# A change to a kernel

A Trainium2 kernel in Tile for eight cores. Each change is traced through the code before it is run; then its result is given, and at the end why.

## The inputs

From the reference program:

~~~python
D_MODEL = 1024
BATCH = 1
SEQ = 256
DEPTH = 2
CTX_LEN = 256
GRID_W = 64
N_MOD = 9
D_FF = 2816
EPS = 1e-6
A_HEADS = 4
A_HEAD_DIM = 128
A_WIDTH = A_HEADS * A_HEAD_DIM
MLSTM_CHUNK = 128
CONV_W = 3
B_GROUPS = 4
B_GROUP_DIM = 128
B_WIDTH = B_GROUPS * B_GROUP_DIM
SGU_CHUNK = 128
EVEN_IN = 4 * A_WIDTH + 4 * A_HEADS + 2 * B_WIDTH
EVEN_MIX = A_WIDTH + B_WIDTH
C_HEADS = 16
C_KV_HEADS = 4
C_GROUP = C_HEADS // C_KV_HEADS
C_HEAD_DIM = 64
WINDOW = 128
ATTN_BLOCK = 128
ODD_QKV = (C_HEADS + 2 * C_KV_HEADS) * C_HEAD_DIM
ROPE_BASE = 10000.0
N_EVEN = (DEPTH + 1) // 2
N_ODD = DEPTH // 2
kernel_name = 'hybrid_mlstm_sgu_swa_dit_block'
f32 = jnp.float32
_drawn_inputs = setup_float32
def setup_float32(seed: int = 0) -> dict:
    key = jax.random.key(0)
    ks = jax.random.split(key, 20)
    D = D_MODEL
    def nrm(k, shape, scale):
        return jax.random.normal(k, shape, jnp.float32) * scale
    is_forget = jnp.array([0.0, 1.0, 0.0, 1.0], jnp.float32)[:, None]
    forget_lin = jnp.linspace(3.0, 6.0, A_HEADS, dtype=jnp.float32)[None, :]
    return {
        'x': nrm(ks[0], (BATCH, SEQ, D), 1.0),
        'c': nrm(ks[1], (BATCH, D), 1.0),
        'ctx': nrm(ks[2], (BATCH, CTX_LEN, D), 1.0),
        'c_ctx': nrm(ks[3], (D,), 1.0),
        'ada_w': nrm(ks[4], (DEPTH, D, N_MOD * D), 0.5 * D ** -0.5),
        'ada_b': nrm(ks[5], (DEPTH, N_MOD * D), 0.02),
        'ffn_w_in': nrm(ks[6], (DEPTH, 2, D, 2 * D_FF), D ** -0.5),
        'ffn_w_out': nrm(ks[7], (DEPTH, 2, D_FF, D), D_FF ** -0.5),
        'even_w_in': nrm(ks[8], (N_EVEN, D, EVEN_IN), D ** -0.5),
        'even_w_out': nrm(ks[9], (N_EVEN, EVEN_MIX, D), EVEN_MIX ** -0.5),
        'mlstm_conv': nrm(ks[10], (N_EVEN, CONV_W, 2 * A_WIDTH), CONV_W ** -0.5),
        'mlstm_gate_b': is_forget * forget_lin + nrm(ks[11], (N_EVEN, 4, A_HEADS), 0.1),
        'mlstm_norm': 1.0 + nrm(ks[12], (N_EVEN, A_HEADS, A_HEAD_DIM), 0.05),
        'sgu_norm': 1.0 + nrm(ks[13], (N_EVEN, B_WIDTH), 0.05),
        'sgu_ws': nrm(ks[14], (N_EVEN, B_GROUPS, SGU_CHUNK, SGU_CHUNK), SGU_CHUNK ** -0.5),
        'sgu_b': 1.0 + nrm(ks[15], (N_EVEN, B_GROUPS, SGU_CHUNK), 0.1),
        'odd_w_qkv': nrm(ks[16], (N_ODD, D, ODD_QKV), D ** -0.5),
        'odd_w_out': nrm(ks[17], (N_ODD, C_HEADS * C_HEAD_DIM, D), (C_HEADS * C_HEAD_DIM) ** -0.5),
        'attn_sink': nrm(ks[18], (N_ODD, C_HEADS), 0.5),
        'final_norm': 1.0 + nrm(ks[19], (D,), 0.05),
    }
def setup_float32(seed=0):
    import zlib
    import numpy as np
    out = dict(_drawn_inputs(seed))
    spreads = {}
    factors = {'mlstm_norm': 8.0, 'sgu_norm': 7.518, 'sgu_b': 3.764, 'attn_sink': 40.877}
    for name, (base, spread) in spreads.items():
        noise = np.random.default_rng([zlib.crc32(name.encode()), seed]).standard_normal(out[name].shape)
        drawn = base * np.exp(spread * noise) if base else spread * noise
        out[name] = __import__('jax').numpy.asarray(drawn.astype(out[name].dtype))
    for name, factor in factors.items():
        out[name] = (out[name] * factor).astype(out[name].dtype)
    return out
def setup_inputs():
    return {k: jnp.asarray(v).astype(jnp.bfloat16) for k, v in setup_float32(0).items()}
~~~

## The kernel

This version passes the check below. Parts that the changes do not touch are left out, as marked.

~~~python
import numpy as np
import ml_dtypes
import concourse.bass as bass
from concourse import mybir
from contextlib import ExitStack
STOP = 6
BF = mybir.dt.bfloat16
F32 = mybir.dt.float32
AF = mybir.ActivationFunctionType
ALU = mybir.AluOpType
AX = mybir.AxisListType
NEGBIG = -1e30
EPS = 1e-6
GROUP = [list(range(8))]
MW = (128, 128, 96)
ALL8 = ("core_a", "core_b", "hbm")
SYNC = 0.16
def input_shard_spec():
    return {
        "ada_w": (None, ALL8, None),
        "c": (None, ALL8),
        "c_ctx": (ALL8,),
        "ffn_w_out": (None, None, ALL8, None),
        "odd_w_out": (None, ALL8, None),
    }
def _consts():
    P = 128
    p = np.arange(P)
    R, a = p // 16, p % 16
    ident = np.eye(P)
    sel16 = (a[:, None] == np.arange(16)[None]).astype(float)
    hh, aa = np.repeat(np.arange(4), 16), np.tile(np.arange(16), 4)
# ... lines 33 to 40 left out
    def eps_rows(n):
        v = np.float32(EPS * n)
        hi = np.float32(ml_dtypes.bfloat16(v))
        out = np.zeros((P, P), np.float32)
        out[0] = hi
        out[1] = v - hi
        return out
    early = np.concatenate([ident, sel16, eps_rows(1024)[:, 0:32]], 1)
    late = np.concatenate([sel_h, eps_rows(128), band0, band1, rotT], 1)
    t = np.arange(256)
# ... lines 51 to 71 left out
    f = lambda x: np.ascontiguousarray(x).astype(np.float32)
    return b(early), b(late), f(f32s), b(np.stack(core_b)), f(np.stack(core_f))
class Event:
    def __init__(self):
        self.t = None
class Bank:
    def __init__(self, tile):
        self.tile = tile
        self.free = 0.0
class Order:
    def __init__(self, banks):
        self.free = {}
        self.threads = []
        self.banks = [Bank(b) for b in banks]
        self.cur = None
        self.seq = 0
    def spawn(self, gen, at=None, prio=None):
        ev = Event()
        t = at if at is not None else (self.cur["t"] if self.cur else 0.0)
        pr = prio if prio is not None else (self.cur["prio"] if self.cur else 0)
        self.seq += 1
        th = dict(gen=gen, t=t, prio=pr, req=None, ev=ev, seq=self.seq)
        self._advance(th, None)
        return ev
    def _advance(self, th, val):
        prev, self.cur = self.cur, th
        try:
            th["req"] = th["gen"].send(val)
            if th not in self.threads:
                self.threads.append(th)
        except StopIteration:
            th["ev"].t = th["t"]
            if th in self.threads:
                self.threads.remove(th)
        self.cur = prev
    def rel(self, bank):
        bank.free = self.cur["t"]
        self.banks.append(bank)
    def run(self):
        while self.threads:
            best = None
            for th in self.threads:
                r = th["req"]
                if isinstance(r, Event):
                    if r.t is None:
                        continue
# ... lines 118 to 124 left out
                else:
                    st = th["t"] + r
                k = (st, th["prio"], th["seq"])
                if best is None or k < best[0]:
                    best = (k, th)
# ... lines 130 to 134 left out
            r = th["req"]
            if isinstance(r, Event):
                th["t"] = st
                self._advance(th, None)
# ... lines 139 to 150 left out
def dve(n):
    return ("dve", 0.07 + n * 1.04e-3)
def act(n):
    return ("act", 0.055 + n * 0.83e-3)
def pe(count, n, f=1):
    return ("pe", count * f * max(n / 2400.0, 0.027))
def kernel(tc, ins, outs):
    nc = tc.nc
    V, S, T, G, SP = nc.vector, nc.scalar, nc.tensor, nc.gpsimd, nc.sync
    c_early, c_late, c_f32, c_cb, c_cf = _consts()
    d_early = nc.inline_tensor(c_early, name="c_early")
    d_late = nc.inline_tensor(c_late, name="c_late")
    d_f32 = nc.inline_tensor(c_f32, name="c_f32")
    d_cb = nc.inline_tensor(c_cb, name="c_cb")
    d_cf = nc.inline_tensor(c_cf, name="c_cf")
    with ExitStack() as es:
        cp = es.enter_context(tc.sbuf_pool(name="cp", bufs=1))
        wp = es.enter_context(tc.sbuf_pool(name="wp", bufs=1))
        rp = es.enter_context(tc.sbuf_pool(name="rp", bufs=1))
        pp = es.enter_context(tc.psum_pool(name="pp", bufs=1))
        od = Order([pp.tile([128, 512], F32, name=f"bank{i}") for i in range(8)])
        spawn, rel = od.spawn, od.rel
        recv, names = {}, []
        def rbuf(key, shape, dt, share=None):
            recv[key] = recv[share] if share else rp.tile(shape, dt, name="rv_" + key)
            names.append(key)
        rbuf("m0A", [128, 8, 48], F32)
        rbuf("m0B", [128, 8, 96], F32)
        rbuf("m1A", None, None, "m0A")
        rbuf("m1B", None, None, "m0B")
        order = ["0f0", "0mx", "0f1", "1f0", "1mx", "1f1"]
        for s in (0, 1):
            for i, st in enumerate(order):
                if st == "1f1" and s == 0:
                    continue
                rbuf(f"ag{st}{s}", [128, 8, 256], BF, f"ag{order[i - 2]}{s}" if i >= 2 else None)
            rsl = ["0f0", "0f1", "1f0"] + (["1mx", "1f1"] if s else [])
            for i, st in enumerate(rsl):
                rbuf(f"rs{st}{s}", [128, 2, 1024], BF, f"rs{rsl[i - 1]}{s}" if i >= 1 else None)
            rbuf(f"ss{s}", [128, 8, 2], F32)
            rbuf(f"eh{s}", [128, 2, 128], BF)
            rbuf(f"eo{s}", [128, 8, 64], BF)
        rbuf("fin", [128, 2, 1024], BF, "rs0f00" if STOP == 6 else None)
        cc = es.enter_context(tc.collective(
            replica_groups=GROUP, shared_outs=[t_[:] for t_ in {id(v): v for v in recv.values()}.values()],
            sems=len(names)))
        sem = dict(zip(names, cc.sems))
        es.enter_context(tc.manual_schedule())
        pid = SP.partition_id()
        hd = pid // 2
        rl = pid % 2
        def xchg(key, src, dur=1.46, **kw):
            dst = recv[key][:]
            yield ("pool", 0.1)
            inc = cc.remote_dma_broadcast_einops(dst, src, remote_sem=sem[key], **kw)
            cc.wait_inc(sem[key], inc, acquire=[dst])
            yield 0.3
            yield ("dma", dur)
            yield 0.4
        AG = dict(repeat="R p f -> S p R f")
        def ct(name, shape, dt=F32):
            return cp.tile(shape, dt, name=name)
        early = ct("early", [128, 176], BF)
        ident, sel16, epsD = early[:, 0:128], early[:, 128:144], early[:, 144:176]
        cT = ct("cT", [128, 2], BF)
        rows = ct("rows", [16, 128], BF)
        brow = [ct(f"brow{l}", [72, 128], BF) for l in range(2)]
        late = ct("late", [128, 64 + 4 * 128], BF)
        selh, epsH, rotT = late[:, 0:64], late[:, 64:192], late[:, 448:576]
        band = [late[:, 192:320], late[:, 320:448]]
        cb = ct("cb", [128, 1024], BF)
        tri = cb[:, 0:512].rearrange("p (c t) -> p c t", c=2)
        neg = cb[:, 512:1024].rearrange("p (c t) -> p c t", c=2)
        cf = ct("cf", [128, 35])
        gsel = cf[:, 0:32].rearrange("p (g j) -> p g j", g=2)
        fl0, fl1 = cf[:, 32:33], cf[:, 33:34]
        bc = ct("bc", [128, 16 + 128 + 2], BF)
        wg16 = ct("wg16", [128, 8, 16], BF)
        wsr = ct("wsr", [128, 128], BF)
        cs = ct("cs", [128, 512])
        wqk = wp.tile([128, 8, 256], BF, name="wqk")
        wtm = wp.tile([128, 8, 256], BF, name="wtm")
        wog = wp.tile([128, 8, 128], BF, name="wog")
        woE = wp.tile([128, 8, 1024], BF, name="woE")
        woO = wp.tile([128, 1024], BF, name="woO")
        wv = wp.tile([128, 8, 64], BF, name="wv")
        wi_t = [wp.tile([128, 8, 2, 352], BF, name=f"wi{i}") for i in range(2)]
        wo_t = [wp.tile([128, 3, 1024], BF, name=f"wo{i}") for i in range(2)]
        ada_t = [wp.tile([128, 3072], BF, name=f"ada{i}") for i in range(3)]
        xo = [ct(f"xo{s}", [32, 1024], BF) for s in range(2)]
        ready = {}
        inflight = []
        def ev(name):
            return ready.setdefault(name, Event())
        def arrive(name, dur):
            yield ("dma", dur)
            yield 1.9
            if name:
                ev(name).t = od.cur["t"]
        def load(name, dst, src, mb, q=None, after=None):
            q = q or SP
            if after:
                yield ev(after)
            if q is SP and len(inflight) >= 3:
                yield inflight[-3][1]
            yield ("sp" if q is SP else "act", 0.42)
            ins_ = q.dma_start(out=dst, in_=src)
            if q is SP:
                if len(inflight) >= 3:
                    tc.add_manual_dep(ins_.ins, inflight[-3][0].ins.name, mybir.DependencyInfo(
                        mybir.DependencyClass.Sync, mybir.DependencyReason.DATA), reason="pace the loads")
                e = spawn(arrive(name, mb / 0.34), prio=9)
                inflight.append((ins_, e))
            else:
                spawn(arrive(name, mb / 0.34), prio=9)
        def kp_(ap):
            return ap.rearrange("(k p) f -> p k f", p=128)
        def load_w(l, j, after=None):
            i = (2 * l + j) % 2
            src = ins["ffn_w_in"][l, j]
            for g in range(2):
                yield from load(f"wi{l}{j}{g}", wi_t[i][:, :, g, :],
                                kp_(src[:, bass.ds(pid * 352 + g * 2816, 352)]), 0.72, after=after)
            so = ins["ffn_w_out"][l, j]
            yield from load(None, wo_t[i][:, 0:2, :], so[0:256, :].rearrange("(m p) d -> p m d", p=128), 0.52, after=after)
            yield from load(f"wo{l}{j}", wo_t[i][0:96, 2, :], so[256:352, :], 0.2)
        def load_ada(l, c, after=None):
            yield from load(f"ada{l}{c}", ada_t[c][:], ins["ada_w"][l][:, c * 3072:(c + 1) * 3072], 0.79, after=after)
        ew, ow = ins["even_w_in"][0], ins["odd_w_qkv"][0]
        def loads_sp():
            yield from load_ada(0, 0)
            for s, nm in ((0, "ctx"), (1, "x")):
                for t in range(2):
                    yield from load(f"xo{s}{t}", xo[s][t * 16:(t + 1) * 16, :],
                                    ins[nm][0, bass.ds(pid * 16 + t * 128, 16), :], 0.05)
            yield from load_w(0, 0)
            yield from load_ada(0, 1)
            yield from load_ada(0, 2)
            yield from load(None, wqk[:, :, 0:128], kp_(ew[:, bass.ds(hd * 128, 128)]), 0.4)
            yield from load("wqk", wqk[:, :, 128:256], kp_(ew[:, bass.ds(hd * 128 + 512, 128)]), 0.4)
            yield from load("wg16", wg16[:], kp_(ew[:, 2048:2064]), 0.2)
            yield from load("cf", cf[:], d_cf[bass.ds(pid, 1), :, :].rearrange("o p f -> p (o f)"), 0.05)
            yield from load("cb", cb[:], d_cb[bass.ds(pid, 1), :, :].rearrange("o p f -> p (o f)"), 0.26)
            yield from load(None, wtm[:, :, 0:128], kp_(ew[:, bass.ds(hd * 128 + 1024, 128)]), 0.4)
            yield from load("wtm", wtm[:, :, 128:256], kp_(ew[:, bass.ds(hd * 128 + rl * 512 + 2064, 128)]), 0.4)
            yield from load("wog", wog[:], kp_(ew[:, bass.ds(hd * 128 + 1536, 128)]), 0.4)
            for w in range(3):
                yield from load(None, rows[w * 2:w * 2 + 2, :],
                                ins["mlstm_conv"][0, w].rearrange("(j h p) -> j h p", j=2, h=4)[:, bass.ds(hd, 1), :].rearrange("j h p -> (j h) p"), 0.02)
            yield from load(None, rows[14:15, :], ins["sgu_norm"][0:1, bass.ds(hd * 128, 128)], 0.02)
            yield from load(None, rows[15:16, :], ins["mlstm_norm"][0, bass.ds(hd, 1), :], 0.02)
            yield from load(None, bc[:, 16:144], ins["sgu_b"][0, bass.ds(hd, 1), :].rearrange("a b -> (a b)").partition_broadcast(128), 0.05)
            yield from load("small", wsr[:], ins["sgu_ws"][0, bass.ds(hd, 1), :, :].rearrange("o p q -> p (o q)"), 0.05)
            for q in range(4):
                yield from load(f"woE{q}", woE[:, 2 * q:2 * q + 2, :],
                                ins["even_w_out"][0][q * 256:(q + 1) * 256, :].rearrange("(k p) d -> p k d", p=128), 0.52)
            yield from load_w(0, 1)
            for c in range(3):
                yield from load_ada(1, c, after=f"adafree{c}")
            yield from load("sink", bc[:, 144:146], ins["attn_sink"][0, bass.ds(pid * 2, 2)].partition_broadcast(128), 0.05)
            yield from load("cs", cs[:], d_f32[:, :], 0.26)
            yield from load_w(1, 0, after="wfree00")
            yield from load(None, wqk[:, :, 0:128], kp_(ow[:, bass.ds(pid * 128, 128)]), 0.4, after="wqkfree")
            yield from load("wqO", wqk[:, :, 128:192], kp_(ow[:, bass.ds(hd * 64 + 1024, 64)]), 0.4)
            yield from load("wv", wv[:], kp_(ow[:, bass.ds(hd * 64 + 1280, 64)]), 0.4)
            yield from load("woO", woO[:], ins["odd_w_out"][0], 0.26)
            yield from load_w(1, 1, after="wfree01")
        def loads_act():
            yield from load(None, cT[:, 0:1], ins["c_ctx"].rearrange("(p o) -> p o", o=1), 0.1, S)
            yield from load("cT", cT[:, 1:2], ins["c"][0].rearrange("(p o) -> p o", o=1), 0.1, S)
            yield from load("early", early[:], d_early[:, :], 0.05, S)
            yield from load("brow0", brow[0][:], ins["ada_b"][0].rearrange("(b p) -> b p", p=128), 0.03, S)
            yield from load("late", late[:], d_late[:, :], 0.15, S)
            yield from load("brow1", brow[1][:], ins["ada_b"][1].rearrange("(b p) -> b p", p=128), 0.03, S)
            yield from load("gb", bc[:, 0:16], ins["mlstm_gate_b"][0].rearrange("a b -> (a b)").partition_broadcast(128), 0.02, S)
            yield from load("fn", rows[6:14, :], ins["final_norm"].rearrange("(k p) -> k p", p=128), 0.02, S)
        onesD = ct("onesD", [128, 1], BF)
        G.memset(onesD[:], 1.0 / 1024)
        onesH = ct("onesH", [128, 1], BF)
        G.memset(onesH[:], 1.0 / 128)
        mhalf = ct("mhalf", [128, 2])
        G.memset(mhalf[:], -0.5)
        onesF = ct("onesF", [128, 128])
        G.memset(onesF[:], 1.0)
        identF = ct("identF", [128, 128])
        mod = [ct(f"mod{l}", [128, 9, 8, 2]) for l in range(2)]
        biasT = [ct(f"biasT{l}", [128, 9, 8]) for l in range(2)]
        sT = ct("sT", [128, 2], BF)
        E = {}
        h = [ct(f"h{s}", [128, 8, 32]) for s in range(2)]
        class Tiles:
            pass
        st_ = []
        for s in range(2):
            q = Tiles()
            q.sq = ct(f"sq{s}", [128, 256], BF)
            q.g1 = ct(f"g1{s}", [128, 8, 32])
            q.g2 = ct(f"g2{s}", [128, 8, 32])
            q.n = ct(f"n{s}", [128, 8, 32], BF)
            q.tmp = q.g2
            q.r32 = ct(f"r32{s}", [32, 1])
            q.act = ct(f"act{s}", [128, 3, 256], BF)
            q.th = [ct(f"th{s}{i}", [128, 256]) for i in range(2)]
            q.gg = [ct(f"gg{s}{i}", [128, 256]) for i in range(2)]
            q.ys = ct(f"ys{s}", [128, 2, 1024], BF)
            q.nat = ct(f"nat{s}", [128, 16, 128], BF)
            q.qr = ct(f"qr{s}", [128, 2, 258], BF)
            q.f512 = ct(f"f512{s}", [128, 512])
            q.qk = ct(f"qk{s}", [128, 2, 256], BF)
            q.vx = ct(f"vx{s}", [128, 2, 129], BF)
            q.W = ct(f"W{s}", [128, 2 + 2 * s, 256], BF)
            q.Sw = ct(f"Sw{s}", [128, 2 + 2 * s, 256], BF)
            q.ge = q.gg[0][:].rearrange("p (t c) -> p t c", t=2)
            q.sgx = q.th[1][:].rearrange("p (t c) -> p t c", t=2)
            q.mt = q.g1[:].rearrange("p d t -> p (d t)")
            q.tho = q.th[0]
            q.vg = ct(f"vg{s}", [128, 2, 128], BF)
            q.po = ct(f"po{s}", [128, 8, 2, 32], BF)
            q.hp = ct(f"hp{s}", [128, 2, 128], BF)
            q.sqh = ct(f"sqh{s}", [128, 128], BF)
            q.t1 = q.gg[1]
            q.rh = ct(f"rh{s}", [128, 1])
            q.mix = ct(f"mix{s}", [128, 8, 32], BF)
            q.sm = ct(f"sm{s}", [128, 40])
            st_.append(q)
            V.memset(q.qr[:, :, 0:1], 0.0)
            V.memset(q.qr[:, :, 257:258], 0.0)
            V.memset(q.vx[:, :, 128:129], 1.0)
        def init_h(s):
            yield ev("early")
            yield ev(f"xo{s}0")
            yield ev(f"xo{s}1")
            b = yield "bank"
            pt = b.tile
            yield pe(8, 32)
            for d in range(8):
                T.matmul(pt[:, d * 32:(d + 1) * 32], xo[s][:, d * 128:(d + 1) * 128], ident[0:32, 0:32],
                         start=True, stop=True)
            yield dve(256)
            V.tensor_copy(h[s][:], pt[:, 0:256].rearrange("p (d t) -> p d t", d=8))
            rel(b)
        def cond():
            yield ev("cT")
            tz, tz2 = ct("tz", [128, 2]), ct("tz2", [128, 2])
            yield act(2)
            S.activation(tz[:], cT[:], AF.Tanh, scale=0.5)
            yield dve(2)
            V.scalar_tensor_tensor(tz2[:], tz[:], 1.0, cT[:], ALU.add, ALU.mult)
            yield dve(2)
            V.tensor_scalar(sT[:], tz2[:], 0.5, None, ALU.mult)
            ev("sT").t = od.cur["t"]
        def bias_prep(l):
            yield ev(f"brow{l}")
            yield ev("early")
            b = yield "bank"
            pb = b.tile
            yield pe(1, 72)
            T.matmul(pb[:, 0:72], brow[l][:], ident[0:72, 0:72], start=True, stop=True)
            yield dve(72)
            V.tensor_copy(biasT[l][:].rearrange("p m d -> p (m d)"), pb[:, 0:72])
            rel(b)
            for m in (1, 4, 7):
                yield dve(8)
                V.tensor_scalar(biasT[l][:, m, :], biasT[l][:, m, :], 1.0, None, ALU.add)
            ev(f"bias{l}").t = od.cur["t"]
        def mod_part(l, part):
            key = f"m{l}{part}"
            chunks = (0,) if part == "A" else (1, 2)
            yield ev("sT")
            b = yield "bank"
            pm = b.tile
            ncol = 48 * len(chunks)
            for i, c in enumerate(chunks):
                yield ev(f"ada{l}{c}")
                yield pe(24, 2)
                for j in range(24):
                    o = 48 * i + 2 * j
                    T.matmul(pm[:, o:o + 2], ada_t[c][:, j * 128:(j + 1) * 128], sT[:], start=True, stop=True)
                ev(f"adafree{c}").t = od.cur["t"]
            ms = ct("ms_" + key, [128, ncol])
            yield dve(ncol)
# ... lines 432 to 434 left out
            m0, m1 = (0, 3) if part == "A" else (3, 9)
            dst = mod[l][:, m0:m1].rearrange("p m d s -> p (m d) s")
            red = ct("red_" + key, [128, ncol // 2, 2])
            yield dve(ncol * 8)
            V.tensor_reduce(red[:].rearrange("p b s -> p (b s)"), recv[key][:].rearrange("p r c -> p c r"), AX.X, ALU.add)
            yield ev(f"bias{l}")
            yield dve(ncol)
            V.tensor_tensor(dst, red[:], biasT[l][:, m0:m1].rearrange("p m d -> p (m d)").unsqueeze(2).broadcast_to(
                [128, 8 * (m1 - m0), 2]), ALU.add)
            for m in (2, 8):
                if m0 <= m < m1:
                    yield dve(16)
                    V.tensor_scalar(mod[l][:, m], mod[l][:, m], 0.25, None, ALU.mult)
            ev(key).t = od.cur["t"]
        def mcol(l, m, s):
            return mod[l][:, m, :, s].unsqueeze(2).broadcast_to([128, 8, 32])
        def ssq(s):
            q = st_[s]
# ... lines 453 to 455 left out
            yield pe(9, 1)
            T.matmul(b.tile[0:32, 0:1], epsD, onesD[:], start=True, stop=False)
            for d in range(8):
                T.matmul(b.tile[0:32, 0:1], q.sq[:, d * 32:(d + 1) * 32], onesD[:], start=False, stop=(d == 7))
# ... lines 460 to 462 left out
            G.tensor_tensor(q.r32[:], q.r32[:], mhalf[0:32, 0:1], ALU.pow)
            return b
        def norm_send(s, l, msh, msc, key):
            q = st_[s]
            yield ev(f"m{l}A" if msh == 0 else f"m{l}B")
            def scale():
                yield dve(256)
                V.tensor_tensor(q.g1[:], h[s][:], mcol(l, msc, s), ALU.mult)
            e = spawn(scale())
            b = yield from ssq(s)
            yield pe(1, 32, 4)
            T.matmul(b.tile[:, 64:96], q.r32[:].broadcast_to([32, 128]), identF[0:32, 0:32], start=True, stop=True)
            yield e
            yield dve(256)
# ... lines 477 to 481 left out
        def mov(key, k):
            return recv[key][:].rearrange("p r (k t a) -> p k t r a", k=8, t=2)[:, k]
        def movr(key, k):
            return recv[key][:, :, k * 32:(k + 1) * 32]
        def tra(ap):
            return ap.rearrange("p (t r a) -> p t r a", t=2, r=8)
        def natural(s, key):
            src = recv[key][:].rearrange("p r (c a) -> p c r a", c=16)
            for i in range(4):
                yield ("dve", 0.205)
                V.tensor_copy(st_[s].nat[:, 4 * i:4 * i + 4, :].rearrange("p c (r a) -> p c r a", r=8),
                              src[:, 4 * i:4 * i + 4])
        def reduce_back(s, key, m, l):
            rv = recv[key]
            b = yield "bank"
            pr = b.tile
            yield pe(16, 16)
            for t in range(2):
                for d in range(8):
                    o = d * 32 + t * 16
                    T.matmul(pr[:, o:o + 16], rv[:, t, d * 128:(d + 1) * 128], sel16, start=True, stop=True)
            yield from resid(s, l, m, b)
        def resid(s, l, m, b):
            q = st_[s]
            yield ev(f"m{l}A" if m == 2 else f"m{l}B")
            yield dve(256)
            V.tensor_tensor(q.tmp[:], b.tile[:, 0:256].rearrange("p (d t) -> p d t", d=8), mcol(l, m, s), ALU.mult)
            rel(b)
            yield dve(256)
            V.tensor_tensor(h[s][:], h[s][:], q.tmp[:], ALU.add)
        def evict(b, dst, i):
            if i % 2 == 0:
                yield act(512)
                S.copy(dst, b.tile[:])
            else:
                yield dve(512)
                V.tensor_copy(dst, b.tile[:])
            rel(b)
        def ffn(s, l, j):
            q = st_[s]
            key = f"ag{l}f{j}{s}"
            wi, wo = wi_t[(2 * l + j) % 2], wo_t[(2 * l + j) % 2]
            evs = []
            def post(m, b):
                mw = MW[m]
                pg = b.tile
                th, gg = q.th[m % 2], q.gg[m % 2]
                yield act(256)
                S.activation(th[0:mw, :], pg[0:mw, 0:256], AF.Tanh, scale=0.5)
                yield dve(256)
                V.scalar_tensor_tensor(gg[0:mw, :], th[0:mw, :], 1.0, pg[0:mw, 0:256], ALU.add, ALU.mult)
                yield dve(256)
                V.tensor_tensor(q.act[0:mw, m, :], gg[0:mw, :], pg[0:mw, 256:512], ALU.mult)
                rel(b)
            for m in range(3):
                mw = MW[m]
                b = yield "bank"
                for g in range(2):
                    yield ev(f"wi{l}{j}{g}")
                    yield pe(8, 256)
                    for k in range(8):
                        T.matmul(tra(b.tile[0:mw, g * 256:(g + 1) * 256]), wi[:, k, g, m * 128:m * 128 + mw],
                                 mov(key, k), start=(k == 0), stop=(k == 7))
                evs.append(spawn(post(m, b)))
            yield ev(f"wo{l}{j}")
            bs, evo = [], []
            def mm2(b, t, dh, ms):
                for m in ms:
                    mw = MW[m]
                    T.matmul(b.tile[:], q.act[0:mw, m, t * 128:(t + 1) * 128], wo[0:mw, m, dh * 512:(dh + 1) * 512],
                             start=(m == 0), stop=(m == 2))
# ... lines 553 to 560 left out
            for i in range(4):
                yield pe(1, 512)
                mm2(bs[i], i // 2, i % 2, (2,))
                evo.append(spawn(evict(bs[i], q.ys[:, i // 2, (i % 2) * 512:(i % 2 + 1) * 512], i)))
            if s == 1 or l == 1:
                ev(f"wfree{l}{j}").t = od.cur["t"]
            for e in evo:
                yield e
            yield from xchg(f"rs{l}f{j}{s}", q.ys[:], rearrange="R (S a) t d -> S (R a) t d", sizes={"a": 16})
            yield from reduce_back(s, f"rs{l}f{j}{s}", 2 if j == 0 else 8, l)
        def even_prep():
            for n_ in ("early", "fn", "small", "cf", "wg16", "gb", "cb"):
                yield ev(n_)
            b = yield "bank"
            pb = b.tile
            yield pe(2, 64)
            T.matmul(pb[:, 0:16], rows[:], ident[0:16, 0:16], start=True, stop=True)
            T.matmul(pb[:, 128:256], wsr[:], ident, start=True, stop=True)
            cols = ct("cols", [128, 16])
            yield dve(16)
# ... lines 581 to 606 left out
            for i in range(6):
                yield dve(64)
                V.tensor_scalar(dg[:, i, :], ident, cols[:, i:i + 1], None, ALU.mult)
            E["dg"] = dg
            nt = ct("ntri", [128, 2, 256])
# ... lines 612 to 623 left out
            yield dve(2)
            V.tensor_scalar(gr[:, 2:4], cf[:, 32:34], 0.5, None, ALU.mult)
            E["gr"], E["mh"], E["hf0"], E["hf1"] = gr[:, 0:1], gr[:, 1:2], gr[:, 2:3], gr[:, 3:4]
            sb = ct("sbB", [128, 128])
            yield dve(128)
            V.tensor_scalar(sb[:], bc[:, 16:144], fl1, None, ALU.mult)
            E["sb"] = sb
            ev("prep").t = od.cur["t"]
        def fn_prep():
            yield ev("fn")
            yield ev("prep")
            b = yield "bank"
            yield pe(1, 8)
            T.matmul(b.tile[:, 0:16], rows[:], ident[0:16, 0:16], start=True, stop=True)
            fnc = ct("fnc", [128, 8])
            yield dve(8)
            V.tensor_copy(fnc[:], b.tile[:, 6:14])
            rel(b)
            E["fn"] = fnc
            ev("fnc").t = od.cur["t"]
        def bcl(col):
            return col.broadcast_to([128, 128])
        def even(s):
            q, q0 = st_[s], st_[0]
# ... lines 648 to 655 left out
            def conv(bq):
# ... lines 657 to 669 left out
                rel(b)
                ev(f"qk{s}").t = od.cur["t"]
            def gates(bg):
                yield dve(4)
# ... lines 674 to 699 left out
                for t in range(2):
                    T.matmul(pb[:, 128 + t * 128:256 + t * 128], bcl(a_[:, t:t + 1]), identF[:], start=True, stop=True)
                row = pb[:, 128:384]
                init = NEGBIG
# ... lines 704 to 713 left out
                def side():
# ... lines 715 to 720 left out
                    if s == 0:
# ... lines 722 to 728 left out
                        V.tensor_scalar(acx, a_, gt, None, ALU.add)
                        ev("ctxg").t = od.cur["t"]
                    rel(b)
                es_ = spawn(side())
                b2 = yield "bank"
                for c in range(2):
                    yield ("pe", 0.55)
                    o = c * 256
                    T.matmul(b2.tile[:, o:o + 256], ident, E["ngT"][:, c, :], start=True, stop=False)
                    for t in range(2):
                        T.matmul(b2.tile[:, o + t * 128:o + (t + 1) * 128], bcl(nM[:, t:t + 1]), identF[:],
# ... lines 740 to 743 left out
                if s == 1:
                    b3 = yield "bank"
                    yield pe(2, 128, 4)
                    for t in range(2):
                        T.matmul(b3.tile[:, t * 128:(t + 1) * 128], bcl(nM[:, t:t + 1]), identF[:], start=True, stop=True)
                    for c in range(2):
                        yield act(256)
# ... lines 751 to 753 left out
            def vmix(bm):
                pm = bm.tile[:].rearrange("p (t f) -> p t f", t=2)
                yield act(256)
                S.copy(q.vx[:, :, 0:128], pm[:, :, 0:128])
                ev(f"vx{s}").t = od.cur["t"]
                g = pm[:, :, 128:256]
                yield act(256)
# ... lines 761 to 787 left out
                for t in range(2):
                    T.matmul(b.tile[:, t * 128:(t + 1) * 128], q.vg[:, t, :], E["ws"][:], start=True, stop=True)
                for t in range(2):
                    yield dve(128)
# ... lines 792 to 798 left out
            def og(bo):
                yield act(256)
                S.activation(q.tho[:], bo.tile[:, 0:256], AF.Tanh, scale=0.5)
                rel(bo)
                yield dve(256)
                V.tensor_scalar(q.po[:, :, 1, :], q.tho[:].rearrange("p (r t) -> p r t", r=8), 1.0, E["mh"],
                                ALU.add, ALU.mult)
            e_nat = spawn(natural(s, key))
            yield ev("prep")
            yield ev("wqk")
            bq = yield "bank"
            for j in range(2):
                yield pe(8, 256)
                for k in range(8):
                    T.matmul(tra(bq.tile[:, j * 256:(j + 1) * 256]), wqk[:, k, j * 128:(j + 1) * 128], mov(key, k),
                             start=(k == 0), stop=(k == 7))
            e_conv = spawn(conv(bq))
# ... lines 816 to 822 left out
            e_g = spawn(gates(bg))
            yield ev("wtm")
            bm = yield "bank"
            for t in range(2):
                yield pe(8, 256)
                for k in range(8):
                    T.matmul(bm.tile[:, t * 256:(t + 1) * 256], q.nat[:, 2 * k + t, :], wtm[:, k, :],
                             start=(k == 0), stop=(k == 7))
            e_v = spawn(vmix(bm))
            yield ev("wog")
            bo = yield "bank"
            yield pe(8, 256)
            for k in range(8):
                T.matmul(bo.tile[:, 0:256].rearrange("p (r t) -> p r t", r=8), wog[:, k, :], movr(key, k),
                         start=(k == 0), stop=(k == 7))
            if s == 1:
                ev("wqkfree").t = od.cur["t"]
            done["o"] = spawn(og(bo))
            yield e_conv
            yield e_g
            if s == 1:
                yield ev("qk0")
                yield ev("vx0")
            c0 = 0.25 * 128 ** -0.5
            for ks in range(s + 1):
                b = yield "bank"
                yield pe(2, 256)
                for c in range(2):
                    T.matmul(b.tile[:, c * 256:(c + 1) * 256], st_[ks].qk[:, 1, c * 128:(c + 1) * 128], q.qk[:, 0, :],
                             start=True, stop=True)
                yield dve(512)
                V.scalar_tensor_tensor(q.Sw[:, 2 * ks:2 * ks + 2, :].rearrange("p c t -> p (c t)"), b.tile[:], c0,
                                       q.W[:, 2 * ks:2 * ks + 2, :].rearrange("p c t -> p (c t)"), ALU.mult, ALU.mult)
                rel(b)
# ... lines 857 to 870 left out
            def ev1():
                yield act(128)
                S.mul(q.hp[:, 1, :], pn[:, 1, 0:128], dn[:, 1:2])
# ... lines 874 to 883 left out
            for t in range(2):
                T.matmul(ph[:, t * 64:(t + 1) * 64], recv[f"eh{s}"][:, t, :], selh, start=True, stop=True)
            def gate_out():
                yield e_v
                ro = recv[f"eo{s}"][:].rearrange("p (h r) (c t a) -> p h r c t a", r=2, c=2, t=2)
                uo = recv[f"eo{s}"][:].rearrange("p (h r) (c t) -> p h r c t", r=2, c=2)
                yield dve(128)
                V.tensor_tensor(q.mix[:, 4:8, :], uo[:, :, 0, 0, :], uo[:, :, 1, 0, :], ALU.mult)
                for t in range(2):
                    yield dve(64)
                    V.tensor_tensor(q.t1[:, t * 64:(t + 1) * 64].rearrange("p (h a) -> p h a", h=4),
                                    ph[:, t * 64:(t + 1) * 64].rearrange("p (h a) -> p h a", h=4),
                                    ro[:, :, 0, 1, t, :], ALU.mult)
# ... lines 897 to 899 left out
            yield pe(2, 1)
            T.matmul(ph[:, 256:257], epsH, onesH[:], start=True, stop=False)
            T.matmul(ph[:, 256:257], q.sqh[:], onesH[:], start=False, stop=True)
            yield dve(1)
            V.tensor_copy(q.rh[:], ph[:, 256:257])
            yield ("pool", 0.25)
            G.tensor_tensor(q.rh[:], q.rh[:], mhalf[:, 0:1], ALU.pow)
            yield pe(1, 128, 4)
            T.matmul(ph[:, 384:512], bcl(q.rh[:, 0:1]), identF[:], start=True, stop=True)
            yield e_go
            yield dve(128)
# ... lines 911 to 923 left out
        O = {}
        wq = wqk
        def odd_prep():
            yield ev("sink")
            sk = ct("sk", [128, 4])
            yield dve(2)
            V.tensor_copy(sk[:, 0:2], bc[:, 144:146])
            yield dve(2)
            V.tensor_scalar(sk[:, 2:4], bc[:, 144:146], -1.0, None, ALU.mult)
            O["sk"] = sk
            yield ev("wqO")
            yield dve(256)
            V.tensor_copy(wq[:, :, 192:256], wq[:, :, 128:192])
            ev("wqO2").t = od.cur["t"]
        kTc = ct("kTc", [128, 256], BF)
        v1 = [ct(f"v1_{s}", [128, 2, 64], BF) for s in range(2)]
        def odd_v(s, key):
            yield from natural(s, key)
            yield ev("wv")
            b = yield "bank"
            yield pe(16, 64)
# ... lines 945 to 952 left out
        def odd_kv_ctx():
            key = "ag1mx0"
            spawn(odd_v(0, key))
            yield ev("wqO2")
            b = yield "bank"
            yield pe(8, 256)
            for k in range(8):
                T.matmul(tra(b.tile[:, 0:256]), wq[:, k, 128:256], mov(key, k), start=(k == 0), stop=(k == 7))
            yield act(256)
            S.copy(kTc[:], b.tile[:, 0:256])
            rel(b)
            ev("kTc").t = od.cur["t"]
        def odd_attn():
# ... lines 966 to 1002 left out
            def unit(t, j):
# ... lines 1004 to 1019 left out
                P_ = ct(f"P_{u}", [128, 512], BF)
# ... lines 1021 to 1036 left out
                PT = ct(f"PT{u}", [128, 512], BF)
# ... lines 1038 to 1074 left out
            def tr():
                yield ev("fnc")
                yield dve(256)
                V.tensor_tensor(fb[:], h[1][:], E["fn"][:].unsqueeze(2).broadcast_to([128, 8, 32]), ALU.mult)
                for hf in range(2):
                    b = yield "bank"
                    bs.append(b)
                    yield pe(4, 128)
                    for d in range(4):
                        T.matmul(b.tile[0:32, d * 128:(d + 1) * 128], fb[:, hf * 4 + d, :], ident, start=True, stop=True)
# ... lines 1085 to 1120 left out
        def ident_f():
            yield ev("early")
            yield dve(64)
            V.tensor_copy(identF[:], ident)
        spawn(loads_sp(), prio=5)
        spawn(loads_act(), prio=5)
        spawn(ident_f())
        spawn(cond(), prio=2)
        spawn(bias_prep(0), prio=3)
        spawn(mod_part(0, "A"), prio=2)
        spawn(stream(0), prio=0)
        spawn(stream(1), prio=1)
        spawn(mod_part(0, "B"), prio=2)
        spawn(even_prep(), prio=4)
        spawn(fn_prep(), prio=4)
        spawn(bias_prep(1), prio=4)
        spawn(mod_part(1, "A"), prio=4)
        spawn(mod_part(1, "B"), prio=4)
        spawn(odd_prep(), prio=4)
        od.run()
~~~

## The check

Each version is built for the chip and then run in the instruction-level simulator with its race detector on. The run must end, and the outputs must be finite and agree with the reference within bounds. A version can fail by a data race, a semaphore race, a deadlock, NaN or inf, wrong values, a read of memory that it has not written, or a refusal by the build. The simulator fills memory that was never written with NaN and refuses most reads of bytes that still belong to an earlier tile. Tile gives a tile its slot at its first write; tiles of one tag take their slots in the order in which the code first writes them, while other ready work may be reordered; a deadlock over slots is found when the kernel is built. The race detector takes semaphore waits and drains, with what follows from them, as order. Queue order serves between TensorE's matmuls and transposes, except in the row-tile case below; on another engine it does not order a compute instruction's write after an earlier compute instruction's read, whatever the distance. It also counts as data races, when nothing orders them, two engines on one PSUM bank and 32-partition quadrant, reads included; two matmuls from different row tiles of one tiling mode into one bank and quadrant; and two Pool instructions in which different Q7 cores both read or both write the same 16 partitions, the cores being counted from each operand's start partition. A wait on an engine's compute instruction covers its earlier compute instructions. Most reads of SBUF or PSUM bytes last written under another tensor's name are refused, padding included.

## Change 1, to the kernel above

~~~diff
--- before.py
+++ after.py
@@ -196,17 +196,20 @@
             sems=len(names)))
         sem = dict(zip(names, cc.sems))
         es.enter_context(tc.manual_schedule())
-        pid = SP.partition_id()
-        hd = pid // 2
-        rl = pid % 2
         def xchg(key, src, dur=1.46, **kw):
             dst = recv[key][:]
             yield ("pool", 0.1)
             inc = cc.remote_dma_broadcast_einops(dst, src, remote_sem=sem[key], **kw)
             cc.wait_inc(sem[key], inc, acquire=[dst])
+            sent[key] = G.nop()
+            ev("sent_" + key).t = od.cur["t"]
             yield 0.3
             yield ("dma", dur)
             yield 0.4
+        sent = {}
+        ready = {}
+        def ev(name):
+            return ready.setdefault(name, Event())
         AG = dict(repeat="R p f -> S p R f")
         def ct(name, shape, dt=F32):
             return cp.tile(shape, dt, name=name)
@@ -238,62 +241,71 @@
         wo_t = [wp.tile([128, 3, 1024], BF, name=f"wo{i}") for i in range(2)]
         ada_t = [wp.tile([128, 3072], BF, name=f"ada{i}") for i in range(3)]
         xo = [ct(f"xo{s}", [32, 1024], BF) for s in range(2)]
-        ready = {}
         inflight = []
-        def ev(name):
-            return ready.setdefault(name, Event())
         def arrive(name, dur):
             yield ("dma", dur)
             yield 1.9
             if name:
                 ev(name).t = od.cur["t"]
-        def load(name, dst, src, mb, q=None, after=None):
+        def after_of(ins_, dep):
+            tc.add_manual_dep(ins_.ins, dep.ins.name, mybir.DependencyInfo(
+                mybir.DependencyClass.Sync, mybir.DependencyReason.DATA), reason="pace the loads")
+        def load(name, dst, src, mb, q=None, after=None, hold=None):
             q = q or SP
             if after:
                 yield ev(after)
+            if hold:
+                yield ev("sent_" + hold)
             if q is SP and len(inflight) >= 3:
                 yield inflight[-3][1]
             yield ("sp" if q is SP else "act", 0.42)
             ins_ = q.dma_start(out=dst, in_=src)
+            if hold:
+                after_of(ins_, sent[hold])
             if q is SP:
                 if len(inflight) >= 3:
-                    tc.add_manual_dep(ins_.ins, inflight[-3][0].ins.name, mybir.DependencyInfo(
-                        mybir.DependencyClass.Sync, mybir.DependencyReason.DATA), reason="pace the loads")
+                    after_of(ins_, inflight[-3][0])
                 e = spawn(arrive(name, mb / 0.34), prio=9)
                 inflight.append((ins_, e))
             else:
                 spawn(arrive(name, mb / 0.34), prio=9)
         def kp_(ap):
             return ap.rearrange("(k p) f -> p k f", p=128)
-        def load_w(l, j, after=None):
+        def load_wi(l, j, g, after=None, hold=None):
+            yield from load(f"wi{l}{j}{g}", wi_t[(2 * l + j) % 2][:, :, g, :],
+                            kp_(ins["ffn_w_in"][l, j][:, bass.ds(pid * 352 + g * 2816, 352)]), 0.72, after=after, hold=hold)
+        def load_wo(l, j, after=None, hold=None):
             i = (2 * l + j) % 2
-            src = ins["ffn_w_in"][l, j]
-            for g in range(2):
-                yield from load(f"wi{l}{j}{g}", wi_t[i][:, :, g, :],
-                                kp_(src[:, bass.ds(pid * 352 + g * 2816, 352)]), 0.72, after=after)
             so = ins["ffn_w_out"][l, j]
-            yield from load(None, wo_t[i][:, 0:2, :], so[0:256, :].rearrange("(m p) d -> p m d", p=128), 0.52, after=after)
+            yield from load(None, wo_t[i][:, 0:2, :], so[0:256, :].rearrange("(m p) d -> p m d", p=128), 0.52, after=after, hold=hold)
             yield from load(f"wo{l}{j}", wo_t[i][0:96, 2, :], so[256:352, :], 0.2)
-        def load_ada(l, c, after=None):
-            yield from load(f"ada{l}{c}", ada_t[c][:], ins["ada_w"][l][:, c * 3072:(c + 1) * 3072], 0.79, after=after)
+        def load_ada(l, c, after=None, hold=None):
+            yield from load(f"ada{l}{c}", ada_t[c][:], ins["ada_w"][l][:, c * 3072:(c + 1) * 3072], 0.79, after=after, hold=hold)
+        def even_w(w, c0, off, name, hold=None):
+            yield from load(name, w[:, :, c0:c0 + 128], kp_(ins["even_w_in"][0][:, bass.ds(off, 128)]), 0.49, hold=hold)
         ew, ow = ins["even_w_in"][0], ins["odd_w_qkv"][0]
+        SP.dma_start(out=ada_t[0][:], in_=ins["ada_w"][0][:, 0:3072])
+        pid = SP.partition_id()
+        hd = pid // 2
+        rl = pid % 2
         def loads_sp():
-            yield from load_ada(0, 0)
+            spawn(arrive("ada00", 2.35), prio=9)
+            yield 1.2
             for s, nm in ((0, "ctx"), (1, "x")):
-                for t in range(2):
-                    yield from load(f"xo{s}{t}", xo[s][t * 16:(t + 1) * 16, :],
-                                    ins[nm][0, bass.ds(pid * 16 + t * 128, 16), :], 0.05)
-            yield from load_w(0, 0)
+                yield from load(f"xo{s}", xo[s][:].rearrange("(t a) d -> t a d", t=2),
+                                ins[nm][0].rearrange("(t q) d -> t q d", t=2)[:, bass.ds(pid * 16, 16), :], 0.06)
+            yield from load_wi(0, 0, 0)
+            yield from load_wi(0, 0, 1, hold="m0A")
             yield from load_ada(0, 1)
+            yield from load_wo(0, 0, hold="ag0f01")
             yield from load_ada(0, 2)
-            yield from load(None, wqk[:, :, 0:128], kp_(ew[:, bass.ds(hd * 128, 128)]), 0.4)
-            yield from load("wqk", wqk[:, :, 128:256], kp_(ew[:, bass.ds(hd * 128 + 512, 128)]), 0.4)
+            yield from even_w(wqk, 0, hd * 128, None)
+            yield from even_w(wqk, 128, hd * 128 + 512, "wqk", hold="m0B")
             yield from load("wg16", wg16[:], kp_(ew[:, 2048:2064]), 0.2)
-            yield from load("cf", cf[:], d_cf[bass.ds(pid, 1), :, :].rearrange("o p f -> p (o f)"), 0.05)
+            yield from load("cf", cf[:], d_cf[bass.ds(pid, 1), :, :].rearrange("o p f -> p (o f)"), 0.02)
             yield from load("cb", cb[:], d_cb[bass.ds(pid, 1), :, :].rearrange("o p f -> p (o f)"), 0.26)
-            yield from load(None, wtm[:, :, 0:128], kp_(ew[:, bass.ds(hd * 128 + 1024, 128)]), 0.4)
-            yield from load("wtm", wtm[:, :, 128:256], kp_(ew[:, bass.ds(hd * 128 + rl * 512 + 2064, 128)]), 0.4)
-            yield from load("wog", wog[:], kp_(ew[:, bass.ds(hd * 128 + 1536, 128)]), 0.4)
+            yield from even_w(wtm, 0, hd * 128 + 1024, None, hold="rs0f00")
+            yield from even_w(wtm, 128, hd * 128 + rl * 512 + 2064, "wtm")
             for w in range(3):
                 yield from load(None, rows[w * 2:w * 2 + 2, :],
                                 ins["mlstm_conv"][0, w].rearrange("(j h p) -> j h p", j=2, h=4)[:, bass.ds(hd, 1), :].rearrange("j h p -> (j h) p"), 0.02)
@@ -301,24 +313,32 @@
             yield from load(None, rows[15:16, :], ins["mlstm_norm"][0, bass.ds(hd, 1), :], 0.02)
             yield from load(None, bc[:, 16:144], ins["sgu_b"][0, bass.ds(hd, 1), :].rearrange("a b -> (a b)").partition_broadcast(128), 0.05)
             yield from load("small", wsr[:], ins["sgu_ws"][0, bass.ds(hd, 1), :, :].rearrange("o p q -> p (o q)"), 0.05)
+            yield from even_w(wog, 0, hd * 128 + 1536, "wog")
             for q in range(4):
                 yield from load(f"woE{q}", woE[:, 2 * q:2 * q + 2, :],
                                 ins["even_w_out"][0][q * 256:(q + 1) * 256, :].rearrange("(k p) d -> p k d", p=128), 0.52)
-            yield from load_w(0, 1)
+            for g in range(2):
+                yield from load_wi(0, 1, g)
+            yield from load_wo(0, 1)
             for c in range(3):
                 yield from load_ada(1, c, after=f"adafree{c}")
             yield from load("sink", bc[:, 144:146], ins["attn_sink"][0, bass.ds(pid * 2, 2)].partition_broadcast(128), 0.05)
             yield from load("cs", cs[:], d_f32[:, :], 0.26)
-            yield from load_w(1, 0, after="wfree00")
-            yield from load(None, wqk[:, :, 0:128], kp_(ow[:, bass.ds(pid * 128, 128)]), 0.4, after="wqkfree")
+            yield from load("woO", woO[:], ins["odd_w_out"][0], 0.26)
+            yield from load("wv", wv[:], kp_(ow[:, bass.ds(hd * 64 + 1280, 64)]), 0.4)
+            for g in range(2):
+                yield from load_wi(1, 0, g, after="wfree00")
+            yield from load_wo(1, 0)
+            yield from load(None, wqk[:, :, 0:128], kp_(ow[:, bass.ds(pid * 128, 128)]), 0.49, after="wqkfree")
             yield from load("wqO", wqk[:, :, 128:192], kp_(ow[:, bass.ds(hd * 64 + 1024, 64)]), 0.4)
-            yield from load("wv", wv[:], kp_(ow[:, bass.ds(hd * 64 + 1280, 64)]), 0.4)
-            yield from load("woO", woO[:], ins["odd_w_out"][0], 0.26)
-            yield from load_w(1, 1, after="wfree01")
+            for g in range(2):
+                yield from load_wi(1, 1, g, after="wfree01")
+            yield from load_wo(1, 1)
         def loads_act():
-            yield from load(None, cT[:, 0:1], ins["c_ctx"].rearrange("(p o) -> p o", o=1), 0.1, S)
-            yield from load("cT", cT[:, 1:2], ins["c"][0].rearrange("(p o) -> p o", o=1), 0.1, S)
+            yield from load(None, cT[:, 0:1], ins["c_ctx"].rearrange("(p o) -> p o", o=1), 0.02, S)
+            yield from load("cT", cT[:, 1:2], ins["c"][0].rearrange("(p o) -> p o", o=1), 0.02, S)
             yield from load("early", early[:], d_early[:, :], 0.05, S)
+            yield ev("sT")
             yield from load("brow0", brow[0][:], ins["ada_b"][0].rearrange("(b p) -> b p", p=128), 0.03, S)
             yield from load("late", late[:], d_late[:, :], 0.15, S)
             yield from load("brow1", brow[1][:], ins["ada_b"][1].rearrange("(b p) -> b p", p=128), 0.03, S)
@@ -378,8 +398,7 @@
             V.memset(q.vx[:, :, 128:129], 1.0)
         def init_h(s):
             yield ev("early")
-            yield ev(f"xo{s}0")
-            yield ev(f"xo{s}1")
+            yield ev(f"xo{s}")
             b = yield "bank"
             pt = b.tile
             yield pe(8, 32)
~~~

### Trace

1. Hunks in order.
 - `xchg` gains `sent[key] = G.nop()` on Pool and the event `sent_<key>`. `ready`/`ev` move up. `pid`, `hd`, `rl` move below the first load.
 - `load` gains `hold`: a trace-time wait, plus a Sync edge from the DMA to the nop. `load_w` is split into `load_wi` and `load_wo`.
 - `ada_t[0]` is loaded by a bare `SP.dma_start`, with only `arrive("ada00", 2.35)` in the time model.
 - `xo[s]` is loaded by one DMA instead of two, and `init_h` waits on `xo{s}`.
 - Holds are `m0A` (wi001), `ag0f01` (wo00), `m0B` (second half of wqk) and `rs0f00` (first half of wtm).
 - `wog`, `wv` and `woO` change place. The Act queue waits for `sT` before `brow0`.
 - No tile, PSUM bank, pool tag or remote semaphore is added.

2. Names. Is `pid` read before it is set? `load_wi`, `even_w` and `loads_sp` are generators that run at `spawn(loads_sp(), prio=5)`, and `hd = pid // 2` stands above that. The bare load uses no `pid`. `sent = {}` stands after `xchg`, which runs only from later threads. `sent[key]` is assigned before its event gets a time, so `after_of(ins_, sent[hold])` always finds its key.

3. Do the hold keys exist? `names` holds `m0A`, `m0B`, `ag0f0`+`1` = `ag0f01`, and `rs0f0`+`0` = `rs0f00`. `ffn` prints `rs{l}f{j}{s}`, which gives `rs0f00`. Its input key `ag{l}f{j}{s}` gives `ag0f01`. The senders' calls in `mod_part`, `norm_send` and `stream` are left out.

4. Can a hold wait on something that is itself behind the hold?
 - First: wi001 waits for `m0A`. That needs ada00 (bare load), `sT` from `cT` on the Act queue, and a bank. None is behind wi001.
 - Next: wo00 waits for `ag0f01`. That needs `m0A`, `bias0`, `xo1`, `early` and `identF`. `bias0` needs `brow0`, which now follows `sT`, and `sT` needs only `cT`. No wo00 is needed. Stream 0 may already be in its `ffn`, but its first three banks go to `post`, which releases them without wo00, so stream 1's `ssq` can get a bank.
 - Middle: the wqk half waits for `m0B`, which needs ada01 and ada02. Both loads are written before it.
 - Last: the wtm half waits for `rs0f00`, which needs wi000, wi001 and wo00, all earlier in the list.

5. Could bank holding close a cycle? `mod_part(0,"B")`, `(1,"A")` and `(1,"B")` each take a bank after `sT` and then wait for ada. That leaves five of eight. Stream 0's second product collects `bs`, indexed 0 to 3: four banks. Stream 1 then has one free, plus mod0B's once that finishes. Stream 1 receives `ag0f01` about when wo00 is on its way, and must still run 48 matmuls of 256 columns, near 5 µs, before wanting its own four. Stream 0's four are evicted by then. The acquisition lines of `ffn` and the bank branch of `run` are left out, so this closes by the time model's numbers only.

6. Could the new edges deadlock on the device? Each edge goes from a DMA to a nop that was emitted before it, since `load` yields the event first. Within one core the emitted order therefore satisfies every edge. Across cores all eight run the same order, so a Pool wait for arrivals needs only sends that precede it everywhere.

7. What does the nop prove? The Trainium skill's PSUM page says a nop's increment can fire while earlier engine work is in flight. Here the edge only paces loads. The held targets wi001, wo00, wqk and wtm are first loads of their tiles, with no Pool reader or writer in the printed lines, so no data order rests on it.

8. Moved reloads. `load_wo(1, 0)` has no `after`, but follows two `load_wi(1, 0, g, after="wfree00")` in the same generator. `wfree00` is set after stream 1's last `mm2`, so the reload is emitted after those reads and gets its write-after-read waits. `load_wo(1, 1)` follows `wfree01` likewise. `wv` and `woO` have tiles of their own with a single writer, so moving them earlier overwrites nothing. `wog` still sets `wog` before `even` reads it.

9. First load and pacing. The bare DMA is not in `inflight`. That shifts the pacing edges by one load, but the matmuls reading `ada_t[0]` are traced accesses and carry their own wait on the DMA.

10. Shapes of the `xo` DMA. The source `[256, 1024]` becomes `[2, 128, 1024]`, sliced to `[2, 16, 1024]`. The destination `[32, 1024]` becomes `[2, 16, 1024]`. Row 16t+a takes token 128t + 16·pid + a, exactly the two former loads. At pid 7 the last token is 128+112+15 = 255, in bounds.

11. Is that destination pattern legal? Dim 0 steps 16 partitions and dim 1 steps one. The Trainium skill's DMA page warns that an SBUF pattern whose later dim steps whole partitions builds and runs but mis-addresses, since the partition comes from dim 0 alone. Taken literally, only partitions 0 and 16 would be addressed, running 16 × 2048 bytes along each. `init_h` would then read unwritten rows of `xo`.

12. Against that, 16t+a is one uniform run of 32 partitions with step one. Unlike `(k p) f -> p k f`, t and a fold into a single leading dim of 32 without changing element order, leaving three dims only on the DRAM side. Whether the lowering folds them is not printed. Unfolded, the failure would be G (unwritten `xo`) or a refusal. Folded, it matches the old loads. This stays the open risk.

13. Weighing. The holds, the nop edges and the reordered loads leave no cycle and no unordered reuse in the printed lines. The riskiest new access is the single `xo` DMA. Its values are right if the two outer destination dims count as one partition walk, as `(t a)` in the rearrange gives them. The forecast is a pass, with a sizeable reserve for that pattern.

Verdict before the run: it passes the check (chance of passing: 62 in 100).

### Result

The version read memory that it had not written, or went out of bounds.

~~~text
concourse.bass_interp.WorkerFailure: Worker process crashed during simulation: 1 (exit code 1), 3 (exit code 1), 4 (exit code 1), 5 (exit code 1), 6 (exit code 1), 7 (exit code 1), 8 (exit code 1)
Worker 1 raised ValueError: xo0_158: access pattern [[16384, 2], [1, 16384]] at element offset 0, with 2-byte elements, spans bytes [0, 32768) of each partition, counted from the tensor's first byte there, but the tensor's bytes there are [0, 2048). On trn2 a run past the end does not wrap into the next partition: it lands on whatever is allocated after the tensor in the same one. Keep the access inside the tensor, or allocate one tensor that covers the whole range
(The other workers' errors are in this exception's `raised`, and on stderr.)
~~~

## Trying a fix

Step 11 found it: `xo[s][:].rearrange("(t a) d -> t a d", t=2)` is `[[16384, 2], [1, 16384]]`, with 16384 = 16 × 1024 elements, so `xo0_158` spans 32768 bytes against 2048. Two DMAs, each on 16 consecutive partitions, keep dim 0 at one row.

~~~diff
--- before.py
+++ after.py
@@ -293,6 +293,7 @@
             yield 1.2
             for s, nm in ((0, "ctx"), (1, "x")):
-                yield from load(f"xo{s}", xo[s][:].rearrange("(t a) d -> t a d", t=2),
-                                ins[nm][0].rearrange("(t q) d -> t q d", t=2)[:, bass.ds(pid * 16, 16), :], 0.06)
+                for t in range(2):
+                    yield from load(f"xo{s}" if t else None, xo[s][t * 16:(t + 1) * 16, :],
+                                    ins[nm][0, bass.ds(pid * 16 + t * 128, 16), :], 0.03)
             yield from load_wi(0, 0, 0)
             yield from load_wi(0, 0, 1, hold="m0A")
~~~

Each destination is now 16 rows of 2048 bytes, as in the version that passed, and `init_h` still waits for `xo{s}`, set only after both halves are emitted. Two more loads enter `inflight`, which moves the pacing edges and the modelled order slightly. The run stopped at this early DMA, so a fault of the nops, holds or moved loads could still be hidden. The build had accepted them, which favours a pass. Chance of passing: 85 in 100.

The patched version passed the check.

The run confirms that two DMAs per stream cure the fault and that nothing behind it fails this check; the patched version was not run on a chip. It gives up the merging of the two `xo` DMAs of each stream and keeps the rest of the change. A 16-partition tile with t along its row would keep the single DMA, with the reads in `init_h` changed to match. The holds and moved loads passed only together, so none is proven alone.

## Why change 1 failed

The deciding rule is on the Trainium skill's DMA page: a DMA takes its SBUF partition from dim 0 only, and later steps run along that partition's row. Before the change, two DMAs on `xo[s][t * 16:(t + 1) * 16, :]` kept the rows in dim 0.

A chip would be harmed (not run): by that page, all but the first row of each half lands in unrelated bytes after `xo` on partitions 0 and 16, and the other 30 rows that `init_h` reads stay unloaded.

The trace in hindsight. Step 12 went wrong. Step 11 had the right rule and the right consequence. Step 12 then set it aside because "t and a fold into a single leading dim of 32". That was assumed. The destination is explicitly split by the rearrange, and the rule speaks of later dims that step whole partitions; a, with its step of one partition, is such a dim. The contrast with `(k p) f -> p k f` does not help: both put a partition step in a non-leading dim. The dims that did merge were a and d; merged or not, they run along one partition. Step 13 named the right access as the riskiest, but its forecast of a pass rests on the same assumption.

Step 10's rows and tokens are right as an intention, but its "exactly the two former loads" holds only for flat indexing. Step 6 speaks of a Pool wait for arrivals, but `cc.wait_inc(sem[key], inc, acquire=[dst])` only declares a count: it executes nothing and itself holds no engine, and this core's later accesses of `dst` wait. The failure does not turn on that. The trace named no second fault, and the patched version showed none.

To carry over. When several DMAs into or out of SBUF are merged into one, write the tile-side pattern as step and count per dim: only dim 0 may step partitions, and the bytes of the later dims must fit the tile's row. The Trainium skill's DMA page exempts only a destination walked through a DGE shape register. A view that splits the partition axis, such as `(t a) d -> t a d`, breaks this when its later partition dim keeps more than one entry, even when its rows are evenly spaced.
